# A change to a kernel

A Trainium2 kernel in raw Bass. Each change is traced through the code before it is run; then its result is given, and at the end why.

## The inputs

From the reference program:

~~~python
D_MODEL = 1024
BATCH = 1
SEQ = 512
DEPTH = 1
DEC_BATCH = 8
DEC_SEQ = 1
PAST_LEN = 2048
PAGE_SIZE = 128
N_HEADS = 8
HEAD_DIM = 64
N_KV_HEADS = 2
ROT_DIM = HEAD_DIM // 4
ROPE_THETA = 500000.0
IDX_HEADS = 4
IDX_DIM = 64
TOPK_MAX = 256
Q_BLOCK = 128
GM_WIDTH = D_MODEL // 2
GM_GROUPS = 8
GM_GROUP_DIM = GM_WIDTH // GM_GROUPS
CHUNK = 128
N_EXPERT_GROUPS = 4
EXPERTS_PER_GROUP = 8
N_EXPERTS = N_EXPERT_GROUPS * EXPERTS_PER_GROUP
EXPERT_TOP_K = 2
D_EXPERT = D_MODEL // 4
EPS = 1e-6
ATTN_WIDTH = N_HEADS * HEAD_DIM
KV_WIDTH = N_KV_HEADS * HEAD_DIM
IN_SIZES = (ATTN_WIDTH, KV_WIDTH, KV_WIDTH, IDX_HEADS * IDX_DIM, IDX_DIM, IDX_HEADS, GM_WIDTH, GM_WIDTH, 2 * D_MODEL)
D_IN = sum(IN_SIZES)
N_PAGES = PAST_LEN // PAGE_SIZE
N_POOL_PAGES = (DEC_BATCH * N_PAGES * 5) // 4
kernel_name = "hybrid_dsa_gmlp_hmoe_step"
~~~

The reference program's inputs, by name, type and shape:

~~~text
x_prompt: float32 [1, 512, 1024]
x_sample: float32 [8, 1, 1024]
c_prompt: float32 [1, 1024]
c_sample: float32 [8, 1024]
cache_k: float32 [1, 160, 128, 2, 64]
cache_v: float32 [1, 160, 128, 2, 64]
cache_kidx: float32 [1, 160, 128, 64]
page_table: int32 [8, 16]
w_ada: float32 [1, 1024, 6144]
b_ada: float32 [1, 6144]
norm_mix_g: float32 [1, 1024]
norm_ffn_g: float32 [1, 1024]
w_in: float32 [1, 1024, 4164]
q_norm_g: float32 [1, 64]
k_norm_g: float32 [1, 64]
kidx_norm_g: float32 [1, 64]
gm_ln_g: float32 [1, 512]
gm_ln_b: float32 [1, 512]
gm_spatial_w: float32 [1, 8, 128, 128]
gm_spatial_b: float32 [1, 8, 128]
w_proj_attn: float32 [1, 512, 1024]
w_proj_gmlp: float32 [1, 512, 1024]
w_out: float32 [1, 1024, 1024]
w_router_group: float32 [1, 1024, 4]
b_router_group: float32 [1, 4]
w_router_expert: float32 [1, 1024, 32]
b_router_expert: float32 [1, 32]
w_expert_gate: float32 [1, 32, 1024, 256]
w_expert_up: float32 [1, 32, 1024, 256]
w_expert_down: float32 [1, 32, 256, 1024]
~~~

## The kernel

This version passes the check below. Parts that the changes do not touch are left out, as marked.

~~~python
from contextlib import ExitStack
import numpy as np
import concourse.bass as bass
from concourse import mybir
F32 = mybir.dt.float32
I32 = mybir.dt.int32
U32 = mybir.dt.uint32
ALU = mybir.AluOpType
ACT = mybir.ActivationFunctionType
AX_X = mybir.AxisListType.X
P = 128
D = 1024
KD = D // P
SEQ = 512
NT = SEQ // P
NS = 8
TOK = SEQ + NS
# ... lines 18 to 23 left out
ROT = HD // 4
# ... lines 25 to 27 left out
TOPK_S = min(256, (PAST + 1) // 4)
GM, GG, GD = 512, 8, 64
CHUNK = 128
NEG, EPG = 4, 8
NE = NEG * EPG
# ... lines 33 to 36 left out
QI, KI, WI, VV = 0, 256, 320, 324
# ... lines 38 to 60 left out
N_DOUBLE = 3
DOUBLE_AT = (8, 14, 20)
N_MAIN = NE + N_DOUBLE
# ... lines 64 to 86 left out
BLOCKS, RANK_AT = block_schedule()
# ... lines 88 to 93 left out
def constant_fields():
# ... lines 95 to 117 left out
    f["iota"] = np.tile(np.arange(P, dtype=np.float32), (P, 1))
# ... lines 119 to 132 left out
    f["group"] = np.tile(NEG + np.arange(NE) // EPG, (P, 1))
# ... lines 134 to 148 left out
    f["half_at"] = half + SKIP
# ... lines 150 to 158 left out
class Lane:
    def __init__(self, engine, semaphore):
        self.engine, self.semaphore, self.count = engine, semaphore, 0
    def mark(self, instruction):
        instruction.then_inc(self.semaphore, 1)
        self.count += 1
    def wait(self):
        if self.count:
            self.engine.wait_ge(self.semaphore, self.count)
    def then(self, instruction):
        self.mark(instruction)
        self.wait()
class Banks:
# ... lines 172 to 176 left out
    def begin(self, pe, name, *banks):
        before = {self.at[self.last[b]] for b in banks if self.last[b] is not None}
# ... lines 179 to 192 left out
    def wait_drained(self, engine, name):
        b, n = self.at[name]
        engine.wait_ge(self.free[b], n + 1)
# ... lines 196 to 200 left out
def decoder_step(nc, io):
    ctx = ExitStack()
    with ctx:
        def sb(name, shape, dt=F32):
            return ctx.enter_context(nc.sbuf_tensor(name, shape, dt))
        def sem(name):
            return ctx.enter_context(nc.semaphore(name))
# ... lines 208 to 219 left out
        def C(name):
            o, n = CONST_AT[name]
            return const[:, o:o + n]
# ... lines 223 to 266 left out
        rstd = stat[:, 24:29]
# ... lines 268 to 309 left out
        x2 = at(0, (NT + 1) * D).rearrange("p (t n) -> p t n", n=D)
        T5, n36 = NT + 1, NEG + NE
        mod2 = {"gate1": (at(19456, D), at(5120, D)), "scale2": (at(22784, D), at(6144, D)),
                "shift2": (at(21760, D), at(26196, D))}
        gate2_s, gate2_h = at(5120, D), at(6144, 512)
        gain2 = at(27648, D)
        t2 = [at(27648 + D * i, D) for i in range(2)]
# ... lines 317 to 319 left out
        best = at(21056, T5 * 16).rearrange("p (t n) -> p t n", t=T5)
        best_i = at(21136, T5 * 16).bitcast(U32).rearrange("p (t n) -> p t n", t=T5)
        junk32 = at(21216, NE)
        slot_hot = at(23808, 4 * P).rearrange("p (i c n) -> p i c n", i=2, c=2)
        pick_hot, gate_hot = (at(o, 4 * NE).rearrange("p (i c n) -> p i c n", i=2, c=2) for o in (24320, 24448))
        b_router, c_router = at(24576, n36), at(24612, n36)
        junk2 = at(25172, 512)
        so_far = at(25684, T5 * NE).rearrange("p (t n) -> p t n", t=T5)
        e_logits, e_mask = at(25844, NE), at(25876, NE)
        shift_T = at(25908, KD)
        logits = at(27220, T5 * (NEG + n36)).rearrange("p (t n) -> p t n", t=T5)
        chosen = at(27440, T5 * NE).rearrange("p (t n) -> p t n", t=T5)
        pick_table = at(31744, 4 * SB).rearrange("p (h d n) -> p h d n", h=2, d=2)
        gate_table = at(32768, 4 * SB).rearrange("p (h d n) -> p h d n", h=2, d=2)
        sent = at(6656, N_MAIN)
        r = sb("router", [P, 630])
        router_at = [0]
        def rt(n):
            router_at[0] += n
            assert router_at[0] <= 630
            return r[:, router_at[0] - n:router_at[0]]
        def by_choice(a):
            return a.rearrange("p (t c) -> p t c", c=2)
        group_f = rt(T5)
        expert_f, place, minus_best, gate_of = (by_choice(rt(2 * T5)) for _ in range(4))
        g_sum, e_ratio, p_first, ms2 = (rt(T5) for _ in range(4))
        ssq_half = rt(2 * T5).rearrange("p (h t) -> p h t", h=2)
        g_exp = rt(NEG)
        count, load_key, load_rank, doubled, n_over, n_over2 = (rt(1) for _ in range(6))
        load_row, rank_gt = rt(NE), rt(NE)
        item_hot = rt(N_MAIN)
        order = rt(NE).bitcast(I32)
        over_cmp = rt(8)
        gate_tab, sample_gate = rt(N_BLOCKS), rt(N_BLOCKS)
        dest_tab, token_tab = rt(N_BLOCKS).bitcast(I32), rt(N_BLOCKS).bitcast(I32)
        over_start, over_double, over_pos, over_ok = (rt(2 * T5) for _ in range(4))
        over_i, over_slot_i = rt(2 * T5).bitcast(I32), rt(2 * T5).bitcast(I32)
        over_ended = rt(N_OVER)
        over_expert = rt(N_OVER).bitcast(I32)
        pair_count = rt(1).bitcast(I32)
        next_token, next_dest = rt(2).bitcast(I32), rt(2).bitcast(I32)
# ... lines 361 to 374 left out
        over_hot = at(30336, 2 * T5 * 2 * N_OVER).rearrange("p (a n) -> p a n", n=2 * N_OVER)
        over_sel = at(30208, 2 * T5 * NE).rearrange("p (a n) -> p a n", n=NE)
# ... lines 377 to 383 left out
        banks = Banks(bank_full, bank_free)
# ... lines 385 to 414 left out
        squared, rstd2_ready = sem("squared"), sem("rstd2_ready")
        router_scaled = sem("router_scaled")
        t2_ready = sem("t2_ready")
        t2_stored = [sem(f"t2_stored{i}") for i in range(2)]
# ... lines 419 to 426 stand in the diff
        gu_got = [sem(f"gu_got{k}") for k in range(BUFFERS)]
        dn_got = [sem(f"dn_got{k}") for k in range(BUFFERS)]
        x_got = [sem(f"x_got{i}") for i in range(X_BUFFERS)]
        y_stored = [sem(f"y_stored{i}") for i in range(2)]
# ... lines 431 to 440 left out
        picked_in = [sem(f"picked_in{t}") for t in range(T5)]
# ... lines 442 to 460 left out
        ROUTE = [(P, 0), (NS, NT), (P, 1), (P, 2), (P, 3)]
        ORDER = [(0, P, 0), (1, P, 1), ("S", NS, NT), (2, P, 2), (3, P, 3)]
        half_rows = io["t2_rows"].rearrange("r (h n) -> (r h) n", h=2)
        picks = io["expert_rows"].rearrange("r (h n) -> (r h) n", h=2)[0:4 * TOK, :]
        def lone_wait(engine, semaphore, value, passed):
            engine.wait_ge(semaphore, value)
            engine.sem_inc(passed, 1)
# ... lines 468 to 483 left out
        def _(pe):
            def grouped(name, b, width, weights, lhs, bias=None):
                banks.begin(pe, name, b)
                if bias is not None:
                    pe.matmul(psum[0:32, b, 0:width], ident[0:12, bias:bias + 1].broadcast_to([12, 32]),
                              ada_bias[0:12, :], start=True, stop=False, tile_position=(0, 0))
                for k in range(KD):
                    j = k % 4
                    mm = pe.matmul(psum[32 * j:32 * j + 32, b, 0:width], lhs[:, k, :], weights[:, k, :],
                                   start=(k < 4 and (j > 0 or bias is None)), stop=(k >= 4),
# ... lines 494 to 600 left out
            for qb in range(1, NT):
                L = (qb + 1) * P
# ... lines 603 to 635 left out
                    rows_tile("C", NC, b // 2 - 1, 6 + (b // 2 - 1) % 2)
# ... lines 637 to 647 left out
            rows_tile("C", NC, 3, 7)
# ... lines 649 to 699 left out
            def att_scores(g):
                qb, kv = groups[g]
                L = (qb + 1) * P
# ... lines 703 to 824 left out
            def modulation_columns():
# ... lines 826 to 829 left out
                for m, name in enumerate(("scale2", "shift2")):
                    for k in range(KD):
                        mm = pe.matmul(psum[:, 6, m * KD + k:m * KD + k + 1], mod2[name][0][0:1, k * P:(k + 1) * P],
                                       C("ones")[0:1, 0:1], start=True, stop=True)
                banks.filled(mm, "columns")
            def router_shift():
                pe.wait_ge(router_in, 32)
                banks.wait_drained(pe, "columns")
                banks.begin(pe, "shifted", 7)
# ... lines 839 to 841 left out
                banks.filled(mm, "shifted")
            rows_slice("O0", 512, {2: modulation_columns, 3: router_shift})
            def x2_transposes(i):
                n, t = ROUTE[i]
                src = x2[0:n, t] if t < NT else t2[1][0:n]
                if t < NT:
                    pe.wait_ge(x2_ready, i + 1)
                else:
                    pe.wait_ge(t2_ready, i + 1)
# ... lines 851 to 856 left out
            def router_logits(i):
                n, t = ROUTE[i]
# ... lines 859 to 867 left out
            def places(i):
                n, t = ROUTE[i]
                pe.wait_ge(chosen_ready, i + 1)
                banks.begin(pe, ("place", t), 3)
                if i:
                    pe.matmul(psum[:, 3, 0:NE], C("ones"), chosen[:, 0, :] if i == 1 else so_far[:, i - 1, :],
                              start=True, stop=False)
                mm = pe.matmul(psum[:, 3, 0:NE], C("before"), chosen[:, t, :], start=(i == 0), stop=True)
                banks.filled(mm, ("place", t))
            def slot_sums(i, name, hot):
                n, t = ROUTE[i]
                b = 2 if name == "picks" else 7
                pe.wait_ge(slots_ready if name == "picks" else gates_ready, i + 1)
                if i == 0:
                    banks.begin(pe, name, b)
                for c in range(2):
                    mm = pe.matmul(psum[0:NE, b, 0:P], hot[0:n, i % 2, c, :], slot_hot[0:n, i % 2, c, :],
                                   start=(i == 0 and c == 0), stop=(i == T5 - 1 and c == 1))
                if i == T5 - 1:
                    banks.filled(mm, name)
                else:
                    mm.then_inc(pick_summed if name == "picks" else gate_summed, 1)
            def pick_sums(i):
                slot_sums(i, "picks", pick_hot)
            def gate_sums(i):
                slot_sums(i, "gate_sums", gate_hot)
# ... lines 894 to 926 left out
                for name, sel, b, rows in (("adaP", "sel_p", b0, P), ("adaS", "sel_s", b1, NS)):
                    banks.begin(pe, (name, c), b)
                    mm = pe.matmul(psum[0:rows, b, :], C(sel), late_G[c - 4], start=True, stop=True)
                    banks.filled(mm, (name, c))
# ... lines 931 to 943 stand in the diff
                cols = slice(0, NE) if h == 0 else slice(NE, N_MAIN)
                mm = pe.matmul(psum[:, 4, cols], pick_table[0:NE, h].rearrange("p d n -> p (d n)"), item_hot[0:NE, cols],
                               start=True, stop=True)
            banks.filled(mm, "tables")
            banks.begin(pe, "order", 3)
            banks.filled(pe.matmul(psum[0:1, 3, 300:300 + NE], C("row")[0:NE, :], item_hot[0:NE, 0:NE], start=True, stop=True),
                         "order")
            def gate_items():
                banks.wait_drained(pe, "gate_sums")
                banks.begin(pe, "gate_items", 7)
                for h in range(2):
                    cols = slice(0, NE) if h == 0 else slice(NE, N_MAIN)
# ... lines 956 to 959 left out
            def over_code():
# ... lines 961 to 966 left out
                pe.matmul(psum[0:1, 5, 341:342], n_over[0:NE], C("ones")[0:NE, 0:1], start=True, stop=True)\
                  .then_inc(over_codes, 1)
            def over_sums():
                pe.wait_ge(over_hot_ready, 1)
                pe.matmul(psum[0:1, 2, 256:256 + N_OVER], C("ones")[0:NE, 0:1], over_ended[0:NE], start=True, stop=True)
                for a in range(2 * T5):
                    slots = over_slots[a // 8][:, a % 8, :]
                    mm = pe.matmul(psum[0:2 * N_OVER, 2, 300:300 + SB], over_hot[:, a, :], slots, start=(a == 0),
                                   stop=(a == 2 * T5 - 1))
# ... lines 976 to 1004 left out
            for name in ("order", "tables", ("adaP", 10), ("adaP", 11), ("adaS", 11)):
# ... lines 1006 to 1010 left out
            for b in range(N_MAIN + 1):
                p = b % 2
                if b < N_MAIN:
                    pos, _, first, _ = BLOCKS[b]
# ... lines 1015 to 1032 left out
                if b + 1 < N_MAIN:
# ... lines 1034 to 1038 left out
                if b >= 1:
                    pos, _, first, _ = BLOCKS[b - 1]
# ... lines 1041 to 1062 left out
        def _(sp):
            sp.dma_start(const[:, :], io["consts"]).then_inc(const_in, 16)
            sp.dma_start(ada_bias[0:12, :], io["b_ada"]).then_inc(ada_bias_in, 16)
            sp.dma_start(c_T[:, :, :], io["c_T"].rearrange("p (k n) -> p k n", k=KD)).then_inc(c_in, 16)
            for n, (name, size) in enumerate(STREAM):
                if n == 1:
                    sp.dma_start(gain1, io["norm_mix_g"].partition_broadcast(P)).then_inc(bias_in, 16)
                if n == 2:
                    sp.dma_start(gains[:, :], io["head_gains"].partition_broadcast(P)).then_inc(bias_in, 16)
                if n >= RING:
                    banks.wait_full(sp, last_use[REPLACES[name]])
                slot = SLOT_OF[name]
                sp.dma_start(ring[:, slot, 0:size], io["stream"][n, :, 0:size]).then_inc(ring_full[slot], 16)
            def expert_src(e):
                return io["experts"].rearrange("e p n -> (e p) n")[bass.ds(e * P, P), :]
            def load_gate_up(k, e, got):
                sp.dma_start(w_gu[k].rearrange("p k n -> p (k n)"), expert_src(e)[:, 0:GU]).then_inc(got, 16)
            def load_down(k, e, got):
                sp.dma_start(w_dn[k].rearrange("p f n -> p (f n)"), expert_src(e)[:, GU:GU + DN]).then_inc(got, 16)
            banks.wait_full(sp, last_use["WA"])
            load_gate_up(0, 0, gu_got[0])
            sp.wait_ge(merged, KD)
            banks.wait_full(sp, ("adaS", 9))
# ... lines 1086 to 1088 left out
            banks.wait_full(sp, last_use["O0"])
            load_gate_up(2, 2, gu_got[2])
            banks.wait_full(sp, last_use["O1"])
            load_gate_up(3, 3, gu_got[3])
            load_gate_up(4, 4, gu_got[4])
            sp.wait_ge(items_ready, 1)
# ... lines 1095 to 1101 stand in the diff
            for pos in range(FIRST, NE + 1):
                if pos < NE:
                    k = pos % BUFFERS
                    expert = sp.value_load(order[0:1, RANK_AT[pos]:RANK_AT[pos] + 1], min_val=FIRST, max_val=NE - 1)
                    sp.wait_ge(gu_full, LAST_BLOCK[pos - BUFFERS] + 1)
                    load_gate_up(k, expert, gu_got[k])
                if pos > FIRST:
                    k = (pos - 1) % BUFFERS
                    sp.wait_ge(y_full, LAST_BLOCK[pos - 1 - BUFFERS] + 1)
                    load_down(k, previous, dn_got[k])
                previous = expert
            sp.wait_ge(over_ready, 1)
            def sp_pair(i):
                for j in range(2):
                    expert = sp.value_load(over_expert[0:1, bass.ds(i * 2 + j, 1)], min_val=0, max_val=NE - 1)
                    if j == 0:
                        sp.wait_ge(y_full, N_MAIN)
                    sp.wait_ge(over_go, i + 1)
                    load_gate_up(2 + j, expert, over_w[j])
                    load_down(2 + j, expert, over_w[j])
                lone_wait(sp, over_stored, i * 32 + 32, over_passed)
            over_pairs(sp, sp_pair)
            by_token = picks.rearrange("(c t h) n -> c t (h n)", c=2, h=2)
            for i in range(2):
                sp.wait_ge(y_stored[i], 16 * ((N_MAIN + 1 - i) // 2))
            for _, n, t in LAST_ORDER:
                for c in range(2):
                    sp.dma_start(picked[c][t][0:n], by_token[c, t * P:t * P + n, :]).then_inc(picked_in[t], 16)
            for i, (_, n, t) in enumerate(LAST_ORDER):
                sp.wait_ge(y_ready, i + 1)
                dst = io["y_p"][t * P:(t + 1) * P, :] if t < NT else io["y_s"]
                sp.dma_start(dst, x2[0:n, t, :]).then_inc(y_outs, 16)
            sp.wait_ge(y_outs, 16 * T5)
        @block.gpsimd
        def _(pool):
            lane = Lane(pool, pool_lane)
            def rsqrt(n_asked, out, in_, width):
                pool.wait_ge(rstd_asked, n_asked)
                pool.tensor_tensor(out, in_, minus_half[:, 0:width], ALU.pow).then_inc(rstd_ready, 1)
# ... lines 1141 to 1148 left out
            rsqrt(1, rstd, ssq, 5)
# ... lines 1150 to 1193 left out
            pool.wait_ge(merged, KD)
            pool.dma_start(gain2, io["norm_ffn_g"].partition_broadcast(P)).then_inc(late_in, 16)
            for t in range(NT):
                pool.dma_start(x2[:, t, :], io["x_prompt"][t * P:(t + 1) * P, :]).then_inc(x2_in, 16)
# ... lines 1198 to 1208 stand in the diff
            def gather(b):
                label = BLOCKS[b][1]
                pool.indirect_dma_start(x_rows[:, b % X_BUFFERS, :], None, half_rows,
                                        bass.IndirectOffsetOnAxis(token_tab[:, label:label + 1], 0),
                                        bounds_check=2 * TOK - 1, oob_is_err=False).then_inc(x_got[b % X_BUFFERS], 16)
            def scatter(b):
                label = BLOCKS[b][1]
                pool.indirect_dma_start(picks, bass.IndirectOffsetOnAxis(dest_tab[:, label:label + 1], 0),
                                        y_rows[:, b % 2, :], None, bounds_check=4 * TOK - 1, oob_is_err=False)\
# ... lines 1218 to 1223 stand in the diff
                    gather(b + X_BUFFERS)
                if b >= 1:
                    pool.wait_ge(y_out, b)
                    scatter(b - 1)
            pool.wait_ge(y_out, N_MAIN)
            scatter(N_MAIN - 1)
            pool.sem_inc(over_go, 1)
            def pool_pair(i):
                for n in range(2):
                    pool.wait_ge(y_stored[n], 16 * ((N_MAIN + 1 - n) // 2))
                for j in range(2):
                    column = bass.ds(i * 2 + N_MAIN + j, 1)
# ... lines 1236 to 1242 left out
                for j in range(2):
# ... lines 1244 to 1252 left out
                    pool.indirect_dma_start(picks, bass.IndirectOffsetOnAxis(next_dest[:, j:j + 1], 0),
# ... lines 1254 to 1256 left out
                pool.sem_inc(over_go, 1)
# ... lines 1258 to 1261 left out
        def _(act):
# ... lines 1263 to 1265 left out
            def evac(name, pairs, func=ACT.Copy, scale=1.0):
                banks.wait_full(act, name)
                for out, in_ in pairs:
                    ins = act.activation(out, in_, func, scale=scale)
                banks.drained(ins, name)
# ... lines 1271 to 1275 left out
            for t in range(NT + 1):
                n = P if t < NT else NS
                act.wait_ge(x_in[t], 16)
                lane.wait()
                ins = act.activation(junk[0:n, :], xbuf[0:n, t, :], ACT.Square, accum_out=ssq[0:n, t:t + 1])
                lane.mark(ins) if t < NT else ins.then_inc(ssq_ready, 1)
# ... lines 1282 to 1295 left out
            def rows_out(name, part, b):
                rows, t = (NS, NT) if part == "S" else (P, part)
                banks.wait_full(act, (name, part))
                for dst, o, w, func in slices[name]:
                    ins = act.activation(dst[0:rows, t, :], psum[0:rows, b, o:o + w], func)
                banks.drained(ins, (name, part))
            def products_out(name):
                width = sum(w for _, _, w, _ in slices[name])
# ... lines 1304 to 1329 left out
            for qb in range(1, NT):
                L = (qb + 1) * P
# ... lines 1332 to 1351 left out
            for half in range(2):
                view = scores[32 * half:32 * half + NS, 0:PAST // 2].rearrange("s (n r e) -> s e r n", r=8, e=2)
                for par in range(2):
                    src = psum[0:NS, 2 * par:2 * par + 2, :].rearrange("s j (r n) -> s (j r) n", r=4)
                    ins = act.activation(view[:, par], src[:, :, 64 * half:64 * half + 64], ACT.Copy)
            banks.drained(ins, "scoresS")
# ... lines 1358 to 1378 left out
            def exponentials(g):
                L = (g // NKV + 1) * P
                act.wait_ge(max_ready, g + 1)
                for j in range(4):
                    s_j = soft[g % 2][:, j, 0:L]
                    ins = act.activation(s_j, s_j, ACT.Exp, bias=mx4[g % 2][:, j:j + 1], accum_out=sum4[g % 2][:, j:j + 1])
                ins.then_inc(exp_ready, 1)
# ... lines 1386 to 1391 left out
            for g, (qb, kv) in enumerate([(qb, kv) for qb in range(NT) for kv in range(NKV)]):
# ... lines 1393 to 1416 left out
            for g in range(2):
                ins = act.activation(soft_s[:, g, :], psum[:, g, 0:TOPK_S + 1], ACT.Exp, bias=mx2[:, g:g + 1],
                                     scale=HD ** -0.5, accum_out=sum2[:, g:g + 1])
                banks.drained(ins, ("att_ss", g))
# ... lines 1421 to 1424 left out
            def mod_out(c):
                m, half = ("gate1", "shift2")[c // 2 - 2], slice(512 * (c % 2), 512 * (c % 2) + 512)
                for g, name, b, rows in ((0, "adaP", 2 + c % 2, P), (1, "adaS", 4 + c % 2, NS)):
                    evac((name, c), [(mod2[m][g][0:rows, half], psum[0:rows, b, :])])
            for c in range(4, 8):
                mod_out(c)
            def square_half(i, n, t, half, ready):
                act.wait_ge(ready, i + 1)
                ins = act.activation(junk2[0:n, :], x2[0:n, t, 512 * half:512 * half + 512], ACT.Square, scale=1.0 / 32.0,
                                     accum_out=ssq_half[0:n, half, t:t + 1])
                ins.then_inc(squared, 1)
                act.wait_ge(squared, T5 * half + i + 1)
            evac(("O0", "s"), [(G[:, 1, :], psum[:, 2, :])])
            for i, (_, n, t) in enumerate(ORDER):
# ... lines 1439 to 1447 left out
            def x2T_out(i):
                n, t = ROUTE[i]
                if i >= 2:
                    banks.wait_full(act, ("logits", ROUTE[i - 2][1]))
# ... lines 1452 to 1454 left out
            def t2_store(i):
                n, t = ROUTE[i]
                act.wait_ge(t2_ready, i + 1)
                act.dma_start(io["t2_rows"][t * P:t * P + n, :], t2[i % 2][0:n, :]).then_inc(t2_stored[i % 2], 16)
            def exponents(i):
                n, t = ROUTE[i]
                act.wait_ge(best_ready, i + 1)
                lane.wait()
                lane.mark(act.activation(g_exp[0:n], logits[0:n, t, NEG:2 * NEG], ACT.Exp, bias=minus_best[0:n, t, 0:1],
                                         accum_out=g_sum[0:n, t:t + 1]))
                act.activation(e_ratio[0:n, t:t + 1], best[0:n, t, 9:10], ACT.Exp, bias=minus_best[0:n, t, 1:2])\
                   .then_inc(exp_ready2, 1)
# ... lines 1467 to 1496 left out
            act.wait_ge(tables_ready, 1)
# ... lines 1498 to 1529 left out
        def _(dve):
            lane = Lane(dve, vector_lane)
            asked = [0]
            def rsqrt_of(ms, sums, count, wait=True):
                asked[0] += 1
                dve.tensor_scalar(ms, sums, 1.0 / count, EPS, ALU.mult, ALU.add).then_inc(rstd_asked, 1)
                if wait:
                    dve.wait_ge(rstd_ready, asked[0])
            def rope(rope_tmp, view, heads):
                nt = view.shape[1]
                t1 = rope_tmp[:, 0:nt * heads * ROT].rearrange("p (t h r) -> p t h r", t=nt, h=heads)
                t2 = rope_tmp[:, nt * heads * ROT:2 * nt * heads * ROT].rearrange("p (t h r) -> p t h r", t=nt, h=heads)
# ... lines 1542 to 1560 left out
            rsqrt_of(ssq, ssq, D, wait=False)
            dve.wait_ge(bias_in, 32)
            for c in range(4):
                m, half = c // 2, slice(512 * (c % 2), 512 * (c % 2) + 512)
                for g, name, b, rows in ((0, "adaP", 2 + c % 2, P), (1, "adaS", 4 + c % 2, NS)):
                    banks.wait_full(dve, (name, c))
                    out = mod1[0:rows, g, m, half]
                    if m == 0:
                        ins = dve.tensor_copy(out, psum[0:rows, b, :])
                    else:
                        ins = dve.scalar_tensor_tensor(out, psum[0:rows, b, :], 1.0, gain1[0:rows, half], ALU.add, ALU.mult)
                    banks.drained(ins, (name, c))
# ... lines 1573 to 1608 left out
            for qb in range(1, NT):
                L = (qb + 1) * P
# ... lines 1611 to 1613 left out
                for h in range(1, IH):
                    ins = dve.scalar_tensor_tensor(s, relu_p[:, h, 0:L], araw[:, qb, WI + h:WI + h + 1], s,
                                                   ALU.mult, ALU.add)
                    if h < IH - 1:
                        lane.then(ins)
                ins.then_inc(relu_p_read, 1)
                dve.wait_ge(relu_p_read, qb)
                lane.mark(dve.tensor_tensor(s[:, L - P:L], s[:, L - P:L], C("causal"), ALU.add))
            lane.wait()
            for _ in range(TOPK_P // 8):
                for qb in range(1, NT):
                    lane.mark(dve.max(top8[:, 8 * (qb - 1):8 * qb], work[:, w_at[qb]:w_at[qb] + (qb + 1) * P]))
                lane.wait()
# ... lines 1627 to 1629 left out
                lane.wait()
# ... lines 1631 to 1664 left out
            lane.wait()
            for t in range(NT + 1):
                lane.mark(dve.bn_aggr(mu_var[:, t, :], bn[:, t, :]))
            lane.wait()
# ... lines 1669 to 1672 left out
            lane.wait()
# ... lines 1674 to 1696 left out
            for g, (qb, kv) in enumerate([(qb, kv) for qb in range(NT) for kv in range(NKV)]):
                L = (qb + 1) * P
# ... lines 1699 to 1714 left out
                lane.then(dve.reciprocal(inv, su))
# ... lines 1716 to 1726 left out
            dve.tensor_scalar(key_bias[0:NS, 0:TOPK_S], idx_f[0:NS], float(PAST), -BIG, ALU.is_equal, ALU.mult)\
# ... lines 1728 to 1740 left out
            lane.then(dve.tensor_tensor(page_hot, spread_dim(C("iota")[:, 0:N_PAGES], 1, 2 * NS),
                                        spread_dim(page_f, 2, N_PAGES), ALU.is_equal))
# ... lines 1743 to 1766 left out
            lane.then(dve.reciprocal(inv2, sum2))
# ... lines 1768 to 1779 left out
            for f in range(KD):
# ... lines 1781 to 1784 left out
                lane.wait()
                dve.tensor_copy(hTs[:, f, 0:NS], hT[:, f, SEQ:TOK]).then_inc(merged, 1)
            dve.wait_ge(late_in, 16)
            for c in (8, 9):
                half = slice(512 * (c % 2), 512 * (c % 2) + 512)
                for g, name, b, rows in ((0, "adaP", 2 + c % 2, P), (1, "adaS", 4 + c % 2, NS)):
                    banks.wait_full(dve, (name, c))
                    banks.drained(dve.scalar_tensor_tensor(mod2["scale2"][g][0:rows, half], psum[0:rows, b, :], 1.0,
                                                           gain2[0:rows, half], ALU.add, ALU.mult), (name, c))
            lane.mark(dve.memset(logits[:, :, 0:NEG], -BIG))
            lane.mark(dve.memset(chosen, 0.0))
            lane.mark(dve.memset(ssq_half, 1.0))
            lane.mark(dve.memset(ms2, 1.0))
            lane.mark(dve.memset(expert_f, 0.0))
            lane.mark(dve.memset(place, 0.0))
            lane.mark(dve.memset(gate_of, 0.0))
            for late in (4, 5):
                banks.wait_drained(dve, ("adaP", late))
                banks.wait_drained(dve, ("adaS", late))
            lane.wait()
            tmps = [0]
            def residual(c, part, rows, t):
                b = 3 if part == "S" else t % 2
                half = slice(512 * c, 512 * c + 512)
                tmp = w_tmp[0:rows, tmps[0] % 2, :]
                if c or tmps[0]:
                    dve.wait_ge(x2_ready if tmps[0] > T5 else x2_half, tmps[0] - T5 if tmps[0] > T5 else tmps[0])
                tmps[0] += 1
                banks.wait_full(dve, (f"O{c}", part))
                banks.drained(dve.tensor_tensor(tmp, psum[0:rows, b, :], mod2["gate1"][part == "S"][0:rows, half], ALU.mult),
                              (f"O{c}", part))
                banks.wait_drained(dve, (f"O{c}", part))
                dve.tensor_tensor(x2[0:rows, t, half], x2[0:rows, t, half], tmp, ALU.add)\
                   .then_inc(x2_ready if c else x2_half, 1)
            dve.wait_ge(x2_in, 16 * T5)
# ... lines 1820 to 1829 left out
            banks.wait_full(dve, "shifted")
            banks.drained(dve.tensor_tensor(c_router, psum[:, 7, 0:n36], b_router, ALU.add), "shifted")
            banks.wait_drained(dve, "shifted")
            def second_residual(i):
                n, t = ROUTE[i]
                residual(1, t if t < NT else "S", n, t)
            def second_norm(i):
                n, t = ROUTE[i]
                out = t2[i % 2][0:n]
# ... lines 1839 to 1847 stand in the diff
                lane.wait()
                banks.wait_full(dve, ("logits", t))
                dve.wait_ge(rstd2_ready, i + 1)
                if t < NT:
                    ins = dve.scalar_tensor_tensor(L[:, NEG:], psum[0:n, 6, 0:n36], rstd[0:n, t:t + 1], c_router[0:n],
                                                   ALU.mult, ALU.add)
                else:
                    ins = dve.tensor_tensor(L[:, NEG:], psum[0:n, 6, 0:n36], b_router[0:n], ALU.add)
                banks.drained(ins, ("logits", t))
# ... lines 1857 to 1861 left out
                lane.then(dve.tensor_tensor(e_logits[0:n], L[:, 2 * NEG:], e_mask[0:n], ALU.add))
# ... lines 1863 to 1866 left out
                lane.wait()
                lane.then(dve.tensor_copy(expert_f[0:n, t], top_i[:, 8:10]))
                iota = C("iota")[0:n, 0:NE]
                lane.then(dve.tensor_scalar(chosen[0:n, t], iota, expert_f[0:n, t, 0:1], None, ALU.is_equal))
                ins = dve.scalar_tensor_tensor(chosen[0:n, t], iota, expert_f[0:n, t, 1:2], chosen[0:n, t],
                                               ALU.is_equal, ALU.add)
# ... lines 1873 to 1881 stand in the diff
                    lane.mark(dve.tensor_scalar(pick_hot[0:n, i % 2, c], iota, expert_f[0:n, t, c:c + 1],
                                                C("pick")[0:n, 2 * t + c:2 * t + c + 1], ALU.is_equal, ALU.mult))
            def to_slots(i):
                n, t = ROUTE[i]
                banks.wait_full(dve, ("place", t))
                lane.wait()
                for c in range(2):
                    ins = dve.scalar_tensor_tensor(junk32[0:n], C("iota")[0:n, 0:NE], expert_f[0:n, t, c:c + 1],
                                                   psum[0:n, 3, 0:NE], ALU.is_equal, ALU.mult,
                                                   accum_out=place[0:n, t, c:c + 1])
                    if c == 0:
                        lane.then(ins)
                banks.drained(ins, ("place", t))
                banks.wait_drained(dve, ("place", t))
                if i >= 2:
                    dve.wait_ge(gate_summed, i - 1)
                for c in range(2):
                    ins = dve.tensor_scalar(slot_hot[0:n, i % 2, c], C("iota")[0:n], place[0:n, t, c:c + 1], None, ALU.is_equal)
# ... lines 1900 to 1918 stand in the diff
            choose(0)
            second_norm(1)
            second_residual(2)
# ... lines 1922 to 1936 stand in the diff
            choose(4)
            to_slots(4)
            banks.wait_full(dve, "counts")
# ... lines 1940 to 1945 left out
            lane.wait()
            lane.then(dve.scalar_tensor_tensor(rank_gt[0:NE], load_row[0:NE], load_key[0:NE], C("ones")[0:NE, 0:NE],
                                               ALU.is_gt, ALU.mult, accum_out=load_rank[0:NE]))
            dve.tensor_scalar(item_hot[0:NE], C("item_rank")[0:NE], load_rank[0:NE], None, ALU.is_equal)\
               .then_inc(items_ready, 1)
# ... lines 1951 to 1973 stand in the diff
                lane.then(dve.tensor_reduce(n_over[0:NE], over_cmp[0:NE], AX_X, ALU.add))
# ... lines 1975 to 1980 stand in the diff
                lane.then(dve.tensor_tensor(gate_tab[:, o], gate_tab[:, o], sample_gate[:, o], ALU.subtract))
            def gate_rows():
                banks.wait_full(dve, "gate_items")
                banks.drained(dve.tensor_copy(gate_tab[:, 0:N_MAIN], psum[:, 7, 0:N_MAIN]), "gate_items")
                banks.wait_drained(dve, "gate_items")
                is_sample(sent, N_MAIN)
            def over_places():
                flat = lambda a: a.rearrange("p t c -> p (t c)")
                dve.wait_ge(over_codes, 1)
                lane.mark(dve.tensor_scalar(over_ended[0:NE], C("iota")[0:NE, 0:N_OVER], psum[0:NE, 5, 340:341], None,
                                            ALU.is_ge))
                lane.mark(dve.tensor_scalar(pair_count[0:1], psum[0:1, 5, 341:342], 1.0, None, ALU.add))
                lane.then(dve.tensor_tensor(over_sel, spread_dim(C("iota")[:, 0:NE], 1, 2 * T5),
                                            spread_dim(flat(expert_f), 2, NE), ALU.is_equal))
                lane.mark(dve.tensor_scalar(pair_count[0:1], pair_count[0:1], 1, None, ALU.logical_shift_right))
                lane.then(dve.tensor_tensor(over_sel, over_sel, spread_dim(psum[:, 5, 300:300 + NE], 1, 2 * T5), ALU.mult))
# ... lines 1997 to 2012 left out
                for slots, o in ((over_slots[0], 0), (over_slots[1], 8)):
                    n = slots.shape[1]
                    lane.mark(dve.tensor_tensor(slots, spread_dim(C("iota")[:, 0:SB], 1, n),
                                                spread_dim(over_pos[:, o:o + n], 2, SB), ALU.is_equal))
                picks_of, gates_of = over_hot[:, :, 0:N_OVER], over_hot[:, :, N_OVER:]
                lane.then(dve.tensor_tensor(gates_of, spread_dim(C("iota")[:, 0:N_OVER], 1, 2 * T5),
                                            spread_dim(over_start, 2, N_OVER), ALU.is_equal))
                lane.then(dve.tensor_tensor(picks_of, gates_of, spread_dim(C("pick"), 2, N_OVER), ALU.mult))
                lane.then(dve.tensor_tensor(gates_of, gates_of, spread_dim(flat(gate_of), 2, N_OVER), ALU.mult))
                dve.sem_inc(over_hot_ready, 1)
# ... lines 2023 to 2030 left out
            def over_sent_to():
                o = slice(N_MAIN, N_BLOCKS)
                lane.wait()
# ... lines 2034 to 2036 left out
                dve.sem_inc(over_ready, 1)
# ... lines 2038 to 2052 left out
            for b in range(N_MAIN + 1):
# ... lines 2054 to 2059 left out
                if b < N_MAIN:
# ... lines 2061 to 2079 left out
            for _, rows, t in LAST_ORDER:
                dve.wait_ge(picked_in[t], 32)
                for c in range(2):
                    x, a = x2[0:rows, t, :], picked[c][t][0:rows]
                    if t == NT:
                        lane.then(dve.tensor_tensor(a, a, gate2_s[0:NS], ALU.mult))
                    ins = dve.tensor_tensor(x, x, a, ALU.add)
                    lane.then(ins) if c == 0 else ins.then_inc(y_ready, 1)
# ... lines 2088 to 2090 left out
def _stream(inputs):
# ... lines 2092 to 2104 left out
    for n, (name, size) in enumerate(STREAM):
# ... lines 2106 to 2108 left out
def _layout(inputs):
# ... lines 2110 to 2113 left out
    a = {
# ... lines 2115 to 2132 left out
        "w_router": _tiles(np.concatenate([x["w_router_group"][0], x["w_router_expert"][0]], 1), NEG + NE),
# ... lines 2134 to 2146 left out
def kernel(**inputs):
# ... lines 2148 to 2151 left out
    io = {k: nc.dram_tensor(f"in_{k}", a.shape, mybir.dt.from_np(a.dtype), kind="ExternalInput").ap()
          for k, a in arrays.items()}
    io |= {k: nc.dram_tensor(f"out_{k}", s, F32, kind="ExternalOutput").ap() for k, s in OUTS.items()}
    io |= {k: nc.dram_tensor(k, s, F32, kind="Internal").ap() for k, s in SCRATCH.items()}
# ... lines 2156 to 2165 left out
~~~

## The check

Each version is built for the chip and then run in the instruction-level simulator with its race detector on. The run must end, and the outputs must be finite and agree with the reference within bounds. A version can fail by a data race, a semaphore race, a deadlock, NaN or inf, wrong values, a read of memory that it has not written, or a refusal by the build. The simulator fills memory that was never written with NaN and refuses most reads of bytes that still belong to an earlier tile.

## Change 1, to the kernel above

~~~diff
--- before.py
+++ after.py
@@ -419,8 +419,8 @@
         best_ready, chosen_ready, exp_ready2 = sem("best_ready"), sem("chosen_ready"), sem("exp_ready2")
         slots_ready, gates_ready = sem("slots_ready"), sem("gates_ready")
         pick_summed, gate_summed = sem("pick_summed"), sem("gate_summed")
-        items_ready, pick_table_ready = sem("items_ready"), sem("pick_table_ready")
-        tables_ready, order_ready = sem("tables_ready"), sem("order_ready")
+        items_ready = sem("items_ready")
+        tables_ready, scaled2 = sem("tables_ready"), sem("scaled2")
         over_counted, over_codes, over_hot_ready = sem("over_counted"), sem("over_codes"), sem("over_hot_ready")
         over_summed, over_rows_ready, over_turned, over_ready = (
             sem("over_summed"), sem("over_rows_ready"), sem("over_turned"), sem("over_ready"))
@@ -931,13 +931,14 @@
             router_logits(4)
             late_spread(10, 0, 1)
             places(4)
+            pe.wait_ge(chosen_ready, T5 + 1)
             banks.begin(pe, "counts", 6)
             pe.matmul(psum[0:NE, 6, 0:NE], C("ones")[:, 0:NE], so_far[:, T5 - 1, :], start=True, stop=True)
             banks.filled(pe.matmul(psum[0:NE, 6, NE:NE + 1], so_far[:, T5 - 1, :], C("ones")[:, 0:1], start=True, stop=True),
                          "counts")
             pick_sums(4)
             late_spread(11, 5, 1)
-            pe.wait_ge(pick_table_ready, 1)
+            banks.wait_drained(pe, "picks")
             pe.wait_ge(items_ready, 1)
             banks.begin(pe, "tables", 4)
             for h in range(2):
@@ -1095,7 +1096,7 @@
             sp.wait_ge(exp_ready2, T5)
             banks.wait_full(sp, ("adaS", 11))
             load_down(4, 4, dn_got[4])
-            sp.wait_ge(order_ready, 1)
+            banks.wait_drained(sp, "order")
             banks.wait_full(sp, "gate_sums")
             load_down(5, 5, dn_got[5])
             load_gate_up(5, 5, gu_got[5])
@@ -1198,11 +1199,47 @@
             pool.dma_start(x2[0:NS, NT, :], io["x_sample"]).then_inc(x2_in, 16)
             pool.dma_start(w_router, io["w_router"].rearrange("p (k n) -> p k n", k=KD)).then_inc(router_in, 16)
             pool.dma_start(b_router, io["b_router"].partition_broadcast(P)).then_inc(router_in, 16)
-            for i, (_, t) in enumerate(ROUTE):
+            def second_rstd(i):
+                n, t = ROUTE[i]
                 pool.wait_ge(squared, T5 + i + 1)
                 lane.then(pool.tensor_scalar(ms2[:, t:t + 1], ssq_half[:, 1, t:t + 1], ssq_half[:, 0, t:t + 1], EPS,
                                              ALU.add, ALU.add))
                 pool.tensor_tensor(rstd[:, t:t + 1], ms2[:, t:t + 1], minus_half[:, 0:1], ALU.pow).then_inc(rstd2_ready, 1)
+            def shifted(i):
+                n, t = ROUTE[i]
+                out = t2[i % 2][0:n]
+                pool.wait_ge(scaled2, i + 1)
+                pool.tensor_tensor(out, out, mod2["shift2"][t == NT][0:n], ALU.add).then_inc(t2_ready, 1)
+            def to_gates(i):
+                n, t = ROUTE[i]
+                pool.wait_ge(exp_ready2, i + 1)
+                p = p_first[0:n, t:t + 1]
+                lane.then(pool.tensor_scalar(p, e_ratio[0:n, t:t + 1], 1.0, g_sum[0:n, t:t + 1], ALU.add, ALU.mult))
+                lane.then(pool.tensor_tensor(gate_of[0:n, t, 0:1], C("ones")[0:n, 0:1], p, ALU.divide))
+                lane.then(pool.tensor_tensor(gate_of[0:n, t, 1:2], gate_of[0:n, t, 0:1], e_ratio[0:n, t:t + 1], ALU.mult))
+                if i >= 2:
+                    pool.wait_ge(gate_summed, i - 1)
+                pool.wait_ge(slots_ready, i + 1)
+                for c in range(2):
+                    ins = pool.tensor_scalar(gate_hot[0:n, i % 2, c], C("iota")[0:n, 0:NE], expert_f[0:n, t, c:c + 1],
+                                             gate_of[0:n, t, c:c + 1], ALU.is_equal, ALU.mult)
+                    if c == 0:
+                        lane.mark(ins)
+                ins.then_inc(gates_ready, 1)
+            second_rstd(0)
+            second_rstd(1)
+            shifted(0)
+            shifted(1)
+            second_rstd(2)
+            shifted(2)
+            to_gates(0)
+            second_rstd(3)
+            to_gates(1)
+            shifted(3)
+            to_gates(2)
+            second_rstd(4)
+            shifted(4)
+            to_gates(3)
             pool.wait_ge(t2_stored[0], 16 * 3)
             pool.wait_ge(t2_stored[1], 16 * 2)
             pool.wait_ge(tables_ready, 1)
@@ -1218,6 +1255,8 @@
                     .then_inc(y_stored[b % 2], 16)
             for b in range(X_BUFFERS):
                 gather(b)
+                if b == 0:
+                    to_gates(4)
             for b in range(N_MAIN):
                 if b + X_BUFFERS < N_MAIN:
                     pool.wait_ge(xT_full, b + 1)
@@ -1839,9 +1878,8 @@
                 dve.wait_ge(rstd2_ready, i + 1)
                 if i >= 2:
                     dve.wait_ge(t2_stored[i % 2], 16 * (i // 2))
-                lane.then(dve.scalar_tensor_tensor(out, x2[0:n, t, :], rstd[0:n, t:t + 1], mod2["scale2"][t == NT][0:n],
-                                                   ALU.mult, ALU.mult))
-                dve.tensor_tensor(out, out, mod2["shift2"][t == NT][0:n], ALU.add).then_inc(t2_ready, 1)
+                dve.scalar_tensor_tensor(out, x2[0:n, t, :], rstd[0:n, t:t + 1], mod2["scale2"][t == NT][0:n],
+                                         ALU.mult, ALU.mult).then_inc(scaled2, 1)
             def choose(i):
                 n, t = ROUTE[i]
                 L, top, top_i = logits[0:n, t], best[0:n, t], best_i[0:n, t]
@@ -1873,9 +1911,11 @@
                 if i == 0:
                     ins.then_inc(chosen_ready, 1)
                 else:
-                    lane.then(ins)
-                    dve.tensor_tensor(so_far[:, i, :], chosen[:, 0, :] if i == 1 else so_far[:, i - 1, :], chosen[:, t, :],
-                                      ALU.add).then_inc(chosen_ready, 1)
+                    ins.then_inc(chosen_ready, 1)
+                    dve.wait_ge(chosen_ready, i + 1)
+                    ins = dve.tensor_tensor(so_far[:, i, :], chosen[:, 0, :] if i == 1 else so_far[:, i - 1, :],
+                                            chosen[:, t, :], ALU.add)
+                    lane.mark(ins) if i < T5 - 1 else ins.then_inc(chosen_ready, 1)
                 if i >= 2:
                     dve.wait_ge(pick_summed, i - 1)
                 for c in range(2):
@@ -1900,19 +1940,6 @@
                     if c == 0:
                         lane.mark(ins)
                 ins.then_inc(slots_ready, 1)
-            def to_gates(i):
-                n, t = ROUTE[i]
-                dve.wait_ge(exp_ready2, i + 1)
-                p = p_first[0:n, t:t + 1]
-                lane.then(dve.tensor_scalar(p, e_ratio[0:n, t:t + 1], 1.0, g_sum[0:n, t:t + 1], ALU.add, ALU.mult))
-                lane.then(dve.reciprocal(gate_of[0:n, t, 0:1], p))
-                lane.then(dve.tensor_tensor(gate_of[0:n, t, 1:2], gate_of[0:n, t, 0:1], e_ratio[0:n, t:t + 1], ALU.mult))
-                for c in range(2):
-                    ins = dve.tensor_scalar(gate_hot[0:n, i % 2, c], C("iota")[0:n, 0:NE], expert_f[0:n, t, c:c + 1],
-                                            gate_of[0:n, t, c:c + 1], ALU.is_equal, ALU.mult)
-                    if c == 0:
-                        lane.mark(ins)
-                ins.then_inc(gates_ready, 1)
             second_residual(0)
             second_residual(1)
             second_norm(0)
@@ -1922,15 +1949,12 @@
             to_slots(0)
             second_norm(2)
             choose(1)
-            to_gates(0)
             second_residual(3)
             to_slots(1)
             choose(2)
-            to_gates(1)
             second_norm(3)
             to_slots(2)
             choose(3)
-            to_gates(2)
             second_residual(4)
             to_slots(3)
             second_norm(4)
@@ -1951,23 +1975,16 @@
             banks.wait_full(dve, "picks")
             banks.drained(dve.tensor_copy(pick_table[0:NE], spread_dim(
                 psum[0:NE, 2, 0:P].rearrange("p (h n) -> p h n", h=2), 2, 2)), "picks")
-            banks.wait_drained(dve, "picks")
-            dve.sem_inc(pick_table_ready, 1)
             def sent_to(token, dest, V, tmp):
                 lane.then(dve.tensor_scalar(tmp, V, C("second_at"), -2.0 * TOK, ALU.is_ge, ALU.mult))
-                lane.mark(dve.scalar_tensor_tensor(token, V, C("half_at"), tmp, ALU.add, ALU.add))
+                ins = dve.scalar_tensor_tensor(token, V, C("half_at"), tmp, ALU.add, ALU.add)
+                ins.then_inc(tables_ready, 1) if tmp is sent else lane.mark(ins)
                 return dve.tensor_scalar(dest, V, C("half_at"), None, ALU.add)
             banks.wait_full(dve, "tables")
             banks.drained(sent_to(token_tab[:, 0:N_MAIN], dest_tab[:, 0:N_MAIN], psum[:, 4, 0:N_MAIN], sent), "tables")
             banks.wait_drained(dve, "tables")
-            lane.wait()
-            dve.sem_inc(tables_ready, 1)
             banks.wait_full(dve, "order")
             banks.drained(dve.tensor_copy(order[0:1], psum[0:1, 3, 300:300 + NE]), "order")
-            banks.wait_drained(dve, "order")
-            dve.sem_inc(order_ready, 1)
-            to_gates(3)
-            to_gates(4)
             def over_blocks():
                 lane.mark(dve.tensor_reduce(doubled[0:NE], item_hot[0:NE, NE:N_MAIN], AX_X, ALU.add))
                 lane.then(dve.tensor_scalar(over_cmp[0:NE], C("over")[0:NE], count[0:NE], None, ALU.is_lt))
@@ -1975,6 +1992,8 @@
                 lane.then(dve.tensor_scalar(n_over[0:NE], n_over[0:NE], doubled[0:NE], 0.0, ALU.subtract, ALU.max))
                 dve.tensor_scalar(n_over2[0:NE], n_over[0:NE], 2.0, None, ALU.mult).then_inc(over_counted, 1)
             def is_sample(tokens, n):
+                if n == N_MAIN:
+                    dve.wait_ge(tables_ready, 1)
                 o = slice(0, N_MAIN) if n == N_MAIN else slice(N_MAIN, N_BLOCKS)
                 lane.then(dve.tensor_copy(tokens, token_tab[:, o]))
                 lane.then(dve.scalar_tensor_tensor(sample_gate[:, o], tokens, 2.0 * SEQ, gate_tab[:, o], ALU.is_ge, ALU.mult))
~~~

### Trace

1. The hunks in order.
 - Semaphores: `pick_table_ready` and `order_ready` go, `scaled2` comes.
 - PE: `counts` also waits `chosen_ready >= T5 + 1`; `tables` waits the drain of `picks` (bank 2).
 - SP: the wait for `order` becomes a wait for its drain (bank 3).
 - Pool: its rstd loop becomes `second_rstd`, and `shifted` (t2, shift2) and `to_gates` (p_first, gate_of, gate_hot) arrive, interleaved; `to_gates(4)` sits after `gather(0)`.
 - DVE `second_norm`: only the scale step, incrementing `scaled2`.
 - DVE `choose`: `chosen_ready` rises at the chosen write, and once more after the last `so_far`.
 - DVE: `to_gates` leaves; `tables_ready` rises on the token instruction; the self-waits for `picks` and `order` go; `is_sample` gains a wait.

2. `chosen_ready` count. choose(0) gives 1, choose(1..3) give 2 to 4. choose(4) gives 5 at the chosen write and 6 at `so_far[4]`. T5 = 5, so `T5 + 1` is 6 and is reached. `places(i)` waits i+1, at most 5. The DVE wait of i+1 is met by its own preceding instruction. It closes without a hang.

3. Does `places(2)` read `so_far[:, 1, :]` before it is written? choose(1) marks that add on the lane. choose(2) runs `lane.wait()` and several `lane.then` before the chosen write that lifts the semaphore to 3. PE waits 3, so the add has finished. places(4) reads `so_far[3]` under wait 5, covered alike; `counts` reads `so_far[4]` under wait 6. The DVE add of trip i reads `so_far[i-1]` after the same lane waits and `chosen[:, t]` after its own `chosen_ready` wait. Each read has its order.

4. t2. For i = 0, DVE scales `t2[0]` and increments `scaled2` to 1; Pool waits 1, adds shift2, and sets `t2_ready` to 1. The store, and PE's transpose of `t2[1]` for the sample, wait on `t2_ready`, so they see the shifted rows. For i = 2 DVE rewrites `t2[0]` after `t2_stored[0] >= 16`, which follows Pool's add. For i = 4 it waits 32. PE's transpose of `t2[1]` (route 1) feeds logits 1, which choose(1) awaits before norm(3). Overwrites are ordered.

5. Is shift2 written when Pool reads it? `mod_out` for c = 6 and 7 precedes `square_half` on ACT, whose queue is strict FIFO. `second_rstd(0)` waits `squared >= 6` before `shifted(0)`, so those copies are done. x2 for the DVE scale comes through `rstd2_ready`, which follows ACT's square after `x2_ready`.

6. Could a weight load overwrite shift2 before the late `shifted(4)`? DVE no longer finishes that read itself. `load_down(4, 4)` waits `items_ready`, `exp_ready2` 5 and adaS 11. The sample's shift2 (26196) is used only by `shifted(1)`, long ordered through `t2_ready` 2 and logits 1. The prompt's is 21760 to 22784. The loads of k = 5 wait `gate_sums` full, hence `gates_ready` 5, which Pool gives after `shifted(4)`. The addresses of the weight buffers are left out, so the only question is which buffer covers 21760; no printed line shows buffer 4 there.

7. Pool order against deadlock. Pool: r0, r1, s0, s1, r2, s2, g0, r3, g1, s3, g2, r4, s4, g3. DVE: res0, res1, norm0, choose0, norm1, res2, slots0, norm2, choose1, res3, slots1, choose2, norm3, slots2, choose3, res4, slots3, norm4, choose4, slots4.
 - s1 needs norm1, after choose0; r2 needs res2, later; no loop.
 - g0 needs slots0 and exponents 0; both precede norm2's successors.
 - g1 needs slots1; r3 needs res3, before it. norm3 needs r3, already issued.
 - slots2 waits `gate_summed >= 1`, from g0. g2 needs slots2 and the same sum. r4 needs res4, after choose3.
 - slots3 waits 2, from g1; slots4 waits 3, from g2; g3 waits 2 and `slots_ready` 4.
 Each Pool wait looks, directly or through ACT or PE, to a DVE event that needs only earlier Pool work. The ACT and PE order between them is mostly left out, but the earlier DVE gates were placed later than these: g0 stood after choose1, g1 after choose2.

8. `to_gates(4)` after `gather(0)`: it waits `exp_ready2` 5, `gate_summed` 3, `slots_ready` 5. Pool reaches it through `tables_ready`, which DVE raises without `to_gates(4)`. PE's last gate sums formerly followed DVE's order copy, so tables cannot sit behind them. No cycle.

9. gate_hot and slot_hot. Pool's rewrite of `gate_hot[i % 2]` waits `gate_summed >= i - 1`, so sum i-2 has read it. PE reads slot_hot under `gates_ready`, given after Pool waited `slots_ready`. The c = 0 write is only lane-marked while c = 1 raises the semaphore; the Trainium skill calls GpSimd strict FIFO per core and counts an instruction complete when all eight cores are, so the second completion covers the first. Each partition stays on its own core between dependent instructions, and `lane.then` waits anyway, which answers the skill's warning on stale cross-core reads.

10. Operands. All are SBUF: p_first, gate_of, e_ratio, g_sum, constants, t2, so the ban on PSUM holds. Pointer scalars on `pool.tensor_scalar` are already used. `ALU.divide` of `C("ones")` by p replaces a reciprocal with the same value; the Trainium skill does not list which ALU operations GpSimd takes, and `ALU.pow` already runs there. A small build risk stays.

11. gate_of is read by DVE in `over_places`. `gate_rows` waits `gate_items`, after `gate_sums` drained, after `gates_ready` 5. The calls' order is left out; run after `gate_rows`, the read is ordered.

12. `tables_ready` now fires before dest_tab is written. Gathers read only token_tab. Scatters wait `y_out`, which needs main-loop work; DVE waits `tables` drained before that. `is_sample` writes `sent`, whose reader is the token instruction; `dve.wait_ge(tables_ready, 1)` closes it, and the token_tab read too.

13. `picks` and `order`: PE's and SP's `wait_drained` take the drain of the very copies that write pick_table and order. PE code is traced first, so the names exist. Bank counts rise in order because `begin` waits for the previous drain.

14. No certain fault was found. The riskiest new access is Pool's in-place add on t2, closed by `pool.wait_ge(scaled2, i + 1)` and `t2_stored`. What remains are the unseen addresses of step 6, the call order of step 11 and divide on GpSimd. The forecast is a pass.

Verdict before the run: it passes the check (chance of passing: 77 in 100).

### Result

The version was refused by the build.

~~~text
AssertionError: tensor_tensor on nc.gpsimd: divide with in0 dt.float32, in1 dt.float32 and out dt.float32 has no Pool-engine datapath: with a floating-point out the Pool engine runs only pow, or add, subtract and mult on floating-point inputs (neuron-cc: NCC_IBIR766 "the Pool engine only supports pow/add/subtract/mult for float TensorTensor", or NCC_IXCG966 / NCC_IXCG083 when in0 is a 32- or 64-bit integer); use nc.vector.tensor_tensor
  line 2175, in kernel: decoder_step(nc, io)
  line 1136, in decoder_step: @block.gpsimd
  line 1235, in _: to_gates(0)
  line 1218, in to_gates: lane.then(pool.tensor_tensor(gate_of[0:n, t, 0:1], C("ones")[0:n, 0:1], p, ALU.divide))
~~~

## Trying a fix

The message refuses `divide` in a `pool.tensor_tensor` whose inputs and output are float32: with a floating-point output the Pool engine runs `pow`, or add, subtract and mult on floating-point inputs. The line it quotes is the one that change 1 put in place of DVE's `reciprocal` when `to_gates` moved to Pool; the first call, `to_gates(0)`, stops the build. Step 10 of the trace named this operand choice as a small build risk. A repair that keeps the step on Pool must supply 1 / p with permitted operations. `minus_half` already serves `second_rstd` as the `pow` exponent, likely -0.5 everywhere, so `pow` followed by a square of the result gives p to the power -1. Moving the step back to DVE would undo that part of the change. The other Pool `tensor_tensor` calls printed use `pow`, `add` or `mult`, so no second place needs mending.

~~~diff
--- before.py
+++ after.py
@@ -1216,5 +1216,6 @@
                 p = p_first[0:n, t:t + 1]
                 lane.then(pool.tensor_scalar(p, e_ratio[0:n, t:t + 1], 1.0, g_sum[0:n, t:t + 1], ALU.add, ALU.mult))
-                lane.then(pool.tensor_tensor(gate_of[0:n, t, 0:1], C("ones")[0:n, 0:1], p, ALU.divide))
+                lane.then(pool.tensor_tensor(gate_of[0:n, t, 0:1], p, minus_half[0:n, 0:1], ALU.pow))
+                lane.then(pool.tensor_tensor(gate_of[0:n, t, 0:1], gate_of[0:n, t, 0:1], gate_of[0:n, t, 0:1], ALU.mult))
                 lane.then(pool.tensor_tensor(gate_of[0:n, t, 1:2], gate_of[0:n, t, 0:1], e_ratio[0:n, t:t + 1], ALU.mult))
                 if i >= 2:
~~~

Both new instructions use operations that the message permits, and p is positive, being one plus an exponential times a sum of exponentials. `lane.then` orders each write before its read, and the extra count stays inside Pool's own lane. No space is added, and rounding should stay within bounds. What weighs against it is that the build stopped early: `is_equal` in `pool.tensor_scalar` and the unseen weight-buffer addresses could still show a hidden fault. Chance of passing: 75 in 100.

The patched version passed the check.

The run confirms that no second fault in the check lay behind the refused `divide`: `is_equal` in `pool.tensor_scalar` builds, and the outputs stay within bounds. The line that fills `minus_half` is left out, so its value was inferred from its name and its use in `rsqrt`, and the run agrees with it. The patched version was not run on a chip. The patch cures the fault for the check, keeps `to_gates` on Pool, and adds one dependent Pool instruction and its rounding.

## Why change 1 failed

The deciding rule comes from the build's message: which ALU operations a `tensor_tensor` may use depends on the engine and on the dtypes, and Pool has no datapath for a floating-point divide. Before the change `dve.reciprocal(gate_of[0:n, t, 0:1], p)` kept this step on the Vector engine, so the rule never applied. The builder asserts while it traces the Pool block; no semaphore or buffer plays a part.

On a chip. The build refuses this version, so no program exists and nothing reaches a chip.

The trace in hindsight. Step 10 went wrong. It noted ``ALU.divide` of `C("ones")` by p` and let it pass because "`ALU.pow` already runs there". One permitted operation says nothing of another. The printed code gave a signal: Pool's inverse square root is `pool.tensor_tensor(out, in_, minus_half[:, 0:width], ALU.pow)`, the reciprocals are `dve.reciprocal`, and no printed Pool line of the earlier kernel divides. The operation was new to that engine, and its legality was the change's least supported point. Step 14 listed it as remaining but named the t2 add as the riskiest access.

Step 9 accepted the c = 0 write of `gate_hot` with only a lane mark. The patched version keeps that mark and passed the race detector.

To carry over. When arithmetic moves from the Vector engine to a `tensor_tensor` on Pool, check its ALU operation and its dtypes against what Pool's `tensor_tensor` accepts: for a float output, pow, or add, subtract and mult on float inputs. A reciprocal of a positive value can be written as pow with a tile of -0.5, followed by a square, as the patched version does.
